# A change to a kernel

A Trainium2 kernel in raw Bass. Each change is traced through the code before it is run; then its result is given, and at the end why.

## The inputs

From the reference program:

~~~python
D_MODEL = 1024
BATCH = 1
SEQ = 1024
DEPTH = 2
N_META = 16
N_A_LAYERS = DEPTH // 2
N_B_LAYERS = DEPTH - N_A_LAYERS
POOL_WINDOWS = (2, 4, 8, 16)
N_POOL_GROUPS = len(POOL_WINDOWS)
POOL_GROUP_DIM = D_MODEL // N_POOL_GROUPS
HEAD_DIM = 64
N_Q_HEADS = D_MODEL // HEAD_DIM
N_KV_HEADS = max(1, N_Q_HEADS // 8)
GROUP = N_Q_HEADS // N_KV_HEADS
ATTN_DIM = N_Q_HEADS * HEAD_DIM
KV_DIM = N_KV_HEADS * HEAD_DIM
WINDOW = 128
BLOCK = 128
N_BUCKETS = 32
MAX_DISTANCE = 128
D_FF = (((8 * D_MODEL + 2) // 3 + 255) // 256) * 256
EPS = 1e-6
PAD_FRONT = (-N_META) % BLOCK
DEPTH_2 = 1
D_MIX = D_MODEL
D_A = D_MIX // 2
D_B = D_MIX - D_A
HEAD_A = 64
G_A = D_A // HEAD_A
HEAD_B = 64
H_B = D_B // HEAD_B
CHUNK = 128
DECAY_RANK = 64
ICLR_RANK = 64
LN_EPS = 1e-5
GN_EPS = 64e-5
ALPHA = (2 * DEPTH_2) ** 0.25
BETA = (8 * DEPTH_2) ** -0.25
N_COLS_A = 3 * D_A
N_COLS_B = 4 * D_B + DECAY_RANK + ICLR_RANK
N_COLS = N_COLS_A + N_COLS_B
_drawn_inputs = setup_inputs
def setup_inputs(seed=0):
    out = dict(first_inputs(seed))
    for name, value in second_inputs(seed + 1).items():
        if name != "x":
            out[name + "_2"] = value
    return out
def setup_inputs(seed=0):
    import zlib
    import numpy as np
    out = dict(_drawn_inputs(seed))
    spreads = {}
    factors = {'b_k': 24.984,
     'b_q': 3.522,
     'sinks': 8.0,
     'ln_v_g_2': 6.254,
     'ln_v_b_2': 28.554,
     'w_up_2': 4.854,
     'k_k_2': 25.876,
     'gn_g_2': 8.0,
     'gn_b_2': 42.921,
     'ln_b_2': 2.858,
     'b_spatial_2': 3.606}
    for name, (base, spread) in spreads.items():
        noise = np.random.default_rng([zlib.crc32(name.encode()), seed]).standard_normal(out[name].shape)
        drawn = base * np.exp(spread * noise) if base else spread * noise
        out[name] = __import__('jax').numpy.asarray(drawn.astype(out[name].dtype))
    for name, factor in factors.items():
        out[name] = (out[name] * factor).astype(out[name].dtype)
    return out
~~~

## The kernel

This version passes the check below. Parts that the changes do not touch are left out, as marked.

~~~python
import concourse.bass as bass
from concourse import mybir
from contextlib import ExitStack, contextmanager
from itertools import count, groupby
f32 = mybir.dt.float32
f32r = mybir.dt.float32r
ALU = mybir.AluOpType
ACT = mybir.ActivationFunctionType
P = 128
D = 1024
KC = D // P
SEQ = 1024
META = 16
NT = SEQ // P
# ... lines 15 to 19 left out
HEADS = 16
# ... lines 21 to 29 left out
C_BAND = C_ID + P
C_PREV = C_BAND + 4 * P
C_MBAND = C_PREV + 4 * META
C_MPREV = C_MBAND + 4 * META
C_HOT = C_MPREV + 4 * META
# ... lines 35 to 45 left out
C_END = C_TRIU64 + P // 2
# ... lines 47 to 50 left out
CHUNK = 64
DA = 512
# ... lines 53 to 125 left out
        self.nc, self.ctx, self.ins, self.out = nc, ctx, ins, out
        self.eps = self.sb(ctx, "eps", [P, 1])
        self.gains_kv = self.sb(ctx, "gains_kv", [P, KC])
        self.ident = self.sb(ctx, "identity", [P, P])
# ... lines 130 to 144 left out
        first = self.first[:, :].rearrange("p (k f) -> p k f", f=P)
        return [first[:, 2 * i:2 * i + 2] for i in range(2)]
    def sb(self, ctx, name, shape, dt=f32, side="left"):
        return ctx.enter_context(self.nc.sbuf_tensor(name, shape, dt, side=side))
    def ps(self, ctx, name, shape, dt=f32):
# ... lines 150 to 170 left out
    def alloc_x(self, ctx, name, tokens, side="left"):
# ... lines 172 to 183 left out
def pool_stage(b, fetch, residual, store, post_gain, pre_gain, bias):
# ... lines 185 to 189 left out
    with b.stage() as ctx:
# ... lines 191 to 197 left out
        scale = b.sb(ctx, "pool_scale_rows", [P, D])
# ... lines 199 to 213 left out
        def rows(t):
            return TILES_META[t][1]
        def cols(t):
            return slice(TILES_META[t][0], TILES_META[t][0] + TILES_META[t][1])
        def placed(x, t):
            if t == 0:
                return x.rearrange("p k (i w) -> p k i w", i=2)[:, :, :, 0:META // 2]
            at = P * (t - 1) + (META // 2 if t <= 4 else META)
# ... lines 222 to 230 left out
        with nc.Block() as block:
# ... lines 232 to 264 left out
            def _(pool):
# ... lines 266 to 269 left out
                for t in range(N):
# ... lines 271 to 273 left out
                    src = cst[0:rows(t), C_BAND:C_MBAND] if t else cst[0:META, C_MBAND:C_HOT]
# ... lines 275 to 423 left out
class Tail:
    STEPS = 5
    def __init__(self, b, ctx, name, tiles, residual, store, post_gain, pre_gain=None, modulate=None, cols=None,
                 ready=None, junk=None, tp=None, sole=False, loads=2, slots=2, lag_2=2, lag_h=3, lag_l=None):
# ... lines 428 to 439 left out
        self.scale = b.sb(ctx, name + "scale", [P, KC]) if modulate else None
# ... lines 441 to 615 left out
    def tensor(self, pe, t):
        s, r = self.s, self.tiles[t][1]
        src = self.b.Y[0:r, t] if self.modulate or self.diagonal else self.xn[0:r, t % 2]
# ... lines 619 to 637 left out
def strassen_ffn(b, fetch, name, layer, off, NS, make_tail, first_gain):
# ... lines 639 to 641 left out
    CUTS = ((0, 256, 256), (256, half, 0)) if off else ((0, half, 0),)
    N = NQ - 2
    R = 6
    BEFORE = 6
    HQ = HALF_Q
# ... lines 647 to 652 left out
    with b.stage() as ctx:
# ... lines 654 to 671 left out
        Y = b.Y[:, :, :].rearrange("p t d -> p (t d)")
# ... lines 673 to 680 left out
        def cache(j):
            x, at = (xh_flat, j) if j < in_h else (xl_flat, j - in_h)
# ... lines 683 to 685 left out
        s = {n: b.sem(ctx, name + n) for n in ("r0", "chi", "clo", "cls", "sv", "sh", "sl", "t", "hi", "lo", "prod", "cp", "c", "g1", "g2", "h", "chain",
                                               "hs", "mt", "first", "zs", "ad", "sum_a", "sum_b", "h2", "l2", "pd", "ev", "acc", "last", "meta", "strips", "msum", "mout")}
# ... lines 688 to 704 left out
        def group(g):
            at = 512 * NS * g + CUTS[0][2]
# ... lines 707 to 725 left out
        def src(q, upper, k):
# ... lines 727 to 735 left out
        ORDER = ("P2", "P1", "P5", "P6", "P3", "P7", "P4")
        steps = [(p, j) for p in ORDER for j in range(HQ)]
# ... lines 738 to 741 left out
        def loads(n):
            p, j = steps[n]
            ra, rb, ca, cb, kb = parts(n)
# ... lines 745 to 754 left out
        def sums(n):
            p = steps[n][0]
            ra, rb, ca, cb, kb = parts(n)
# ... lines 758 to 790 left out
        TOP = tuple(range(FIRST_TILE, FIRST_TILE + 4))
        AT = P7_FIRST + AHEAD + 1
        act_first = {AT + 3 * i: t for i, t in enumerate(TOP)}
# ... lines 794 to 807 left out
        with nc.Block() as block:
# ... lines 809 to 951 left out
            def _(pool):
                if off:
# ... lines 954 to 961 left out
                    def pair(m):
# ... lines 963 to 1084 left out
                        act.wait_ge(s["pd"], tile_done(first, t))
# ... lines 1086 to 1122 left out
                        act.wait_ge(s["pd"], tile_done(LAST, k))
# ... lines 1124 to 1132 left out
            def _(dve):
# ... lines 1134 to 1159 left out
                s1, s3, s4 = (sx_plain[:, n, 1, :, 0:half] for n in range(3))
# ... lines 1161 to 1186 left out
                    dve.tensor_tensor(low[par][:, PIECES_LO[n]], raw[par][:, PIECES_LO[n]], high[par][:, PIECES_HI[n]].bitcast(f32), ALU.subtract).then_inc(s["lo"], 1)
                def at(m, par):
                    return (16 * (m + 1) if par == 0 else 16 * (m + 2), 16 * (m + 2), 16 * (m + 2))
# ... lines 1190 to 1301 left out
                        dve.wait_ge(s["pd"], tile_done(first, t))
# ... lines 1303 to 1335 left out
                            dve.tensor_tensor(b.first_low[:, :], b.first[:, :], b.first_high[:, :].bitcast(f32), ALU.subtract).then_inc(s["first"], 1)
# ... lines 1337 to 1356 left out
            def _(pe):
# ... lines 1358 to 1370 left out
                def meta_down(par, strip, first):
                    for x in range(2):
                        at = 32 * (strip + x)
# ... lines 1374 to 1478 left out
                for n in range(LAST):
# ... lines 1480 to 1498 left out
                        tile(n, t, bank[t], fresh, j == HQ - 1).then_inc(s["pd"], 1)
                    if off and n == 1:
                        meta_pair(N // 2 - 1)
                    if off and n == 7:
                        pe.wait_ge(s["strips"], 4)
                        for y in range(2):
                            if y:
                                pe.wait_ge(s["msum"], 2)
                            for x in range(2):
                                at = slice(32 * x + 64 * y, 32 * x + 64 * y + META)
# ... lines 1509 to 1533 left out
def project_features(b, fetch, name, chunks, small, evac_act, evac_dve=None, raws=3, guests=(), banks=4, within=False, ready_split=False):
# ... lines 1535 to 1545 left out
    def pair(i):
# ... lines 1547 to 1552 left out
        s = {n: b.sem(ctx, name + n) for n in ("r0", "r1", "r2", "small", "gained", "hi", "lo", "unit", "act", "dve")}
# ... lines 1554 to 1629 left out
                        dve.tensor_tensor(wL[:, 0, pair(i)], pieces[i], wH[:, 0, pair(i)].bitcast(f32), ALU.subtract).then_inc(s["lo"], 1)
# ... lines 1631 to 1637 left out
                    dve.tensor_tensor(wL[:, m % 2], raw[:, m % raws], wH[:, m % 2].bitcast(f32), ALU.subtract).then_inc(s["lo"], 1)
# ... lines 1639 to 1684 left out
def project_tokens(b, fetch, name, weights, parts, small, evac, on_act=False, slots=2, raws=3, make_tail=None, order=None, side=None, ready_split=False):
# ... lines 1686 to 1688 left out
    with b.stage() as ctx:
# ... lines 1690 to 1693 left out
        s = {n: b.sem(ctx, name + n) for n in ("r0", "r1", "r2", "k1", "small", "hi", "lo", "left", "unit", "out")}
        src = weights.rearrange("(k p) f -> p k f", p=P)
# ... lines 1696 to 1773 left out
                                dve.tensor_tensor(wL[:, 0, j], lone[j], wH[:, 0, j].bitcast(f32), ALU.subtract).then_inc(s["lo"], 1)
                            continue
                        dve.wait_ge(s["hi"], i + 2 - BEGIN)
                        dve.tensor_tensor(wL[:, c % slots, k:k + 2], raw[:, i % raws], wH[:, c % slots, k:k + 2].bitcast(f32), ALU.subtract).then_inc(s["lo"], 1)
# ... lines 1778 to 1837 left out
class BiasTable:
    W = 3 * P
    COPIES = 16
# ... lines 1841 to 1854 left out
    def sync_table(self, sp, t):
        if t < P // self.COPIES:
            if t == 0:
                sp.wait_ge(self.s_ge, 1)
            rows = self.g[:, :].rearrange("h (o w) -> h o w", o=1).broadcast_to([HEADS, self.COPIES, self.W])
# ... lines 1860 to 1874 left out
class BiasGuest(Guest):
# ... lines 1876 to 1879 left out
    def sync(self, sp, m):
        W = BiasTable.W
# ... lines 1882 to 1890 left out
class AdaGuest(Guest):
    def __init__(self, b, ctx, rows, end):
        self.b, self.rows, self.end = b, rows, end
        Y = b.Y[:, :, :].rearrange("p t d -> p (t d)")
# ... lines 1895 to 2237 left out
class GateGuest(Guest):
    ORDER = [16] + list(range(4, 8)) + list(range(0, 4)) + list(range(8, 16))
# ... lines 2240 to 2346 left out
    def vector(self, dve, m):
        s, gp, cols, PB = self.s, self.gp, self.cols, self.PB
        if m == 2:
            dve.wait_ge(s["in"], 176)
            dve.tensor_scalar(cols[:, 4], cols[:, 2], -1.0, 1.0, ALU.mult, ALU.add).then_inc(s["cols"], 1)
        if 2 <= m < 6:
            c = m - 2
            dve.wait_ge(s["pair"], c + 1)
            for h in range(2):
                dve.tensor_tensor(self.lw[:, 2 * c + h], gp[:, 2 * h], self.w0, ALU.add).then_inc(s["added"], 1)
# ... lines 2357 to 2362 left out
        if 3 <= m < 7:
# ... lines 2364 to 2372 left out
            dve.scalar_tensor_tensor(PB[:, 4 + c], PB[:, 4 + c], cols[:, 4, c:c + 1], self.part, ALU.mult, ALU.add).then_inc(s["key"], 1)
        if 6 <= m < 10:
# ... lines 2375 to 2377 left out
            kk = PB[:, 12 + c]
            dve.tensor_tensor(kk.rearrange("p (j t) -> p j t", j=4), kk.rearrange("p (j t) -> p j t", j=4), gp[:, 0:4, 0:256], ALU.mult).then_inc(s["kk"], 1)
            dve.wait_ge(s["kk"], c + 1)
            dve.scalar_tensor_tensor(self.a[:, c], self.a[:, c], -1.0, kk, ALU.mult, ALU.mult).then_inc(s["ab"], 1)
# ... lines 2382 to 2388 left out
        if 9 <= m < 13:
            c = m - 9
            if c == 0:
                dve.wait_ge(s["pair"], 4)
# ... lines 2393 to 2396 left out
            dve.scalar_tensor_tensor(self.staged[c % 2], PB[:, c], cols[:, 3, c:c + 1], PB[:, 4 + c], ALU.mult, ALU.mult).then_inc(s["rk"], 1)
    def tensor(self, pe, m):
        s, gp = self.s, self.gp
        if 2 <= m < 6:
# ... lines 2401 to 2410 left out
            mm.then_inc(s["pair"], 1)
# ... lines 2412 to 2419 left out
        if 6 <= m < 10:
            c = m - 6
            pe.wait_ge(s["rn"], c + 1)
            if c:
                pe.wait_ge(s["kk"], c)
# ... lines 2425 to 2431 left out
        if 10 <= m < 14:
            c = m - 10
            pe.wait_ge(s["rk"], c + 1)
            pe.wait_ge(s["kk"], 4)
# ... lines 2436 to 2440 left out
def recurrent_inputs(b, PB, tris, out_a, bonus_out, gate_out):
    ins = b.ins
    with b.stage() as ctx:
        W = SEQ + 1
# ... lines 2445 to 2451 left out
        def evac_act(act, m, n, c0, w, bank, s_dve, u):
            if not started:
                started.append(1)
                act.activation(shifted[:, :, 0:1], mu[:, 0:2].rearrange("p (a o) -> p a o", o=1), ACT.Copy, scale=0.0).then_inc(s_zero, 1)
# ... lines 2456 to 2470 left out
class Marks:
    def __init__(self, sem, names):
        self.sem, self.names, self.n = sem, names, 0
    def mark(self, ins, name):
        assert self.names[self.n % len(self.names)] == name, (self.names[self.n % len(self.names)], name)
        self.n += 1
        ins.then_inc(self.sem, 1)
    def wait(self, eng, t, name):
        if t >= 0:
            eng.wait_ge(self.sem, t * len(self.names) + self.names.index(name) + 1)
def recurrence_stage(b, PB, kk, ab, lw, tris, later):
    nc, ins = b.nc, b.ins
    H = CHUNK
    LV = 6
    HL = 2 * (LV - 1)
    r, k, v = (PB[:, 4 * i:4 * i + 4] for i in range(3))
    with b.stage() as ctx:
# ... lines 2488 to 2505 stand in the diff
        inv = b.ps(ctx, "inv_ps", [P, 2, 2, 512])
        wk = b.ps(ctx, "work_ps", [P, 2, 512])
        ch = b.ps(ctx, "chain_ps", [P, 512])
        yp = b.ps(ctx, "y_ps", [P, 512])
        center = b.sb(ctx, "center", [P, H])
        s_in, s_c, s_cen, s_later = (b.sem(ctx, "rec_" + n) for n in ("in", "const", "center", "later"))
# ... lines 2512 to 2531 stand in the diff
            return slice(H * i, H * (i + 1))
        def at(e, q):
            return rows(q if e == 0 else 1 - q)
        def tok(t):
            return slice(P * t, P * (t + 1))
        def chunk(t, q):
            return slice(P * t + H * q, P * t + H * (q + 1))
        def head(e, c):
            return slice(4 * H * e + H * c, 4 * H * e + H * (c + 1))
        def halves_of(x):
            return x.rearrange("p (e g x) -> p e g x", e=2, g=2)
# ... lines 2543 to 2553 stand in the diff
            return inv[:, g].rearrange("p e (s x) -> p (e s) x", s=4)[:, 0:8:5]
        def slot(t, l):
            return (t * (LV - 1) + l - 1) % 2
        with nc.Block() as block:
            @block.sync
            def _(sp):
                src = ins["cst"][:, C_TRIX64:C_END].rearrange("p (l t) -> p l t", t=H)
                for i in range(2):
                    sp.dma_start(cst[:, :, i], src).then_inc(s_in, 16)
                for dst, kept in later:
                    sp.dma_start(dst, kept).then_inc(s_later, 16)
# ... lines 2565 to 2567 left out
            def _(pool):
                pool.memset(S[:, :, :], 0.0).then_inc(s_c, 1)
                pool.wait_ge(s_in, 32)
                pool.tensor_scalar(center[:, :], cst[:, 1, 0], -1.0 / HD, None, ALU.add).then_inc(s_cen, 1)
                def other(t, l):
                    da.wait(pool, t, "lt1")
# ... lines 2574 to 2578 left out
                def start(t):
                    da.wait(pool, t, "xm")
                    pi.mark(pool.tensor_tensor(turned(t), turned(t), wide(eye), ALU.add), "eye")
                    other(t, 1)
                start(0)
                for t in range(NT):
                    for l in range(2, LV):
                        other(t, l)
                    if t + 1 < NT:
                        start(t + 1)
            @block.scalar
            def _(act):
                def exps(t, names):
# ... lines 2592 to 2614 stand in the diff
                    if h >= 2:
                        px.wait(act, t, f"x{h - 2}")
# ... lines 2617 to 2676 stand in the diff
                    po.wait(dve, t - 2, f"u{LV - 1}")
                    half(t, 0, "lt")
                    pd.wait(dve, t - 3, "y1")
                    read(t, 0, "rb")
                def half(t, e, n):
                    m = trix.rearrange("p (o c x) -> p o c x", o=1, c=2).broadcast_to([P, 2, 2, H])
                    src = parts(1)[:, :, 0] if e == 0 else wk[:, 1, 0:4 * H].rearrange("p (g c x) -> p g c x", g=2, c=2)
                    da.mark(dve.tensor_tensor(LT[:, t % 2, :, e].rearrange("p g (c x) -> p g c x", c=2), src, m, ALU.mult), n)
                def read(t, i, n):
                    src = wk[:, :, :].rearrange("p e (c i x) -> p i e c x", c=4, i=2)[:, 0]
                    m = cst[:, 2 + LV, 0:1].rearrange("p o (u x) -> p o u x", u=1).broadcast_to([P, 2, 4, H])
                    da.mark(dve.tensor_tensor(RBK[:, t % 3, i].rearrange("p (e c x) -> p e c x", e=2, c=4), src, m, ALU.mult), n)
                def odd(t):
                    pa.wait(dve, t, "ab1")
                    half(t, 1, "lt1")
                def keys(t):
                    pa.wait(dve, t, "ak")
                    pm.wait(dve, t - 1, "mv")
                    src = wk[:, :, :].rearrange("p e (c i x) -> p i e c x", c=4, i=2)[:, 1]
                    m = cst[:, 0, 0:1].rearrange("p o (u x) -> p o u x", u=1).broadcast_to([P, 2, 4, H])
                    da.mark(dve.tensor_tensor(AK[:, :].rearrange("p (e c x) -> p e c x", e=2, c=4), src, m, ALU.mult), "ak")
                    read(t, 1, "rk")
                def added(t, h):
# ... lines 2700 to 2720 stand in the diff
                    decayed(0, n)
                dve.wait_ge(s_in, 32)
                decayed(0, "rt")
# ... lines 2724 to 2729 stand in the diff
                        if h < 2:
                            if t:
# ... lines 2732 to 2778 stand in the diff
                                mm = both(ab, t, e, c, q)
                    pa.mark(mm, "ab")
                def inner_odd(t):
                    da.wait(pe, t, "rb")
                    for c in range(4):
                        for q in range(2):
                            mm = pe.matmul(wk[rows(q), 1, H * c:H * (c + 1)], ab[rows(1), c, chunk(t, q)], kk[rows(1), c, chunk(t, q)], start=True, stop=True)
                    pa.mark(mm, "ab1")
                def keys(t):
                    if t:
                        am.wait(pe, t - 1, "mv")
                    da.wait(pe, t, "lt1")
                    for c in range(4):
                        for q in range(2):
                            for e in range(2):
                                mm = both(k, t, e, c, q)
                    pa.mark(mm, "ak")
                def inverse_start(t):
                    pi.wait(pe, t, "eye")
                    da.wait(pe, t, "rk")
                    for c in range(4):
                        for q in range(2):
                            for e in range(2):
# ... lines 2802 to 2816 stand in the diff
                    if h >= 2:
                        dl.wait(pe, t, f"a{h - 2}")
                    else:
                        aa.wait(pe, t, "xi")
                        dl.wait(pe, t - 1, f"a{h + HL - 2}")
                    for cc in range(2):
                        c, o = 2 * g + cc, slice(H * cc, H * (cc + 1))
                        for q in range(2):
                            for e in range(2):
                                mm = pe.matmul(inv[at(e, q), g, e, P * e + H * cc:P * e + H * (cc + 1)], Uo[rows(q), slot(t, l), g, e, o], Xi(t, e, c, q), start=True, stop=True)
                    pp.mark(mm, f"p{h}")
                def update(t, h):
                    l, g = 1 + h // 2, h % 2
                    al.wait(pe, t, f"m{h}")
                    for cc in range(2):
                        c, o = 2 * g + cc, slice(H * cc, H * (cc + 1))
                        if l < LV - 1:
                            for q in range(2):
                                for e in range(2):
                                    x0 = 0 if e else P
                                    pe.matmul(inv[rows(q), g, e, x0 + H * cc:x0 + H * (cc + 1)], XT(t, e, c, q), mid[at(e, q), g, e, o], start=True, stop=True)
                        for q, e in ((0, 0), (1, 0), (1, 1), (0, 1)):
                            mm = pe.matmul(inv[at(e, q), g, 0, (2 + e) * P + H * cc:(2 + e) * P + H * (cc + 1)], mid[at(e, q), g, e, o], XT(t, e, c, q), start=True, stop=True)
                    px.mark(mm, f"x{h}")
                def values(t):
# ... lines 2842 to 2929 stand in the diff
                        if more:
                            if h == 3:
                                inner(t + 1)
                            if h == 4:
                                inner_odd(t + 1)
                            if h == 6:
                                keys(t + 1)
# ... lines 2937 to 2943 stand in the diff
                            values(t)
                        if t < NT:
                            product(t, h)
                        if h:
                            if t < NT:
                                update(t, h - 1)
                        elif t:
                            update(t - 1, HL - 1)
def recurrent_output(b, PB, bv, later, joined, gates):
    nc, ins = b.nc, b.ins
    y, gated = PB[:, 0:4], PB[:, 12:16]
    with b.stage() as ctx:
# ... lines 2956 to 2971 left out
        with nc.Block() as block:
# ... lines 2973 to 2982 left out
            def _(pool):
                pool.memset(eps[:, :], 64e-5).then_inc(s["eps"], 1)
                for i in range(8):
                    c, t = sl(i)
                    pool.wait_ge(s["aff"], i + 1)
                    pool.tensor_tensor(y[:, c, t], y[:, c, t], bv[:, c, t], ALU.add).then_inc(s["sum"], 1)
# ... lines 2989 to 3003 left out
            def _(act):
# ... lines 3005 to 3008 left out
                for i in range(2):
                    act.wait_ge(s["mm"], i + 1)
                    act.activation(sd[:, i, 0], pp[0:8, i], ACT.Sqrt, bias=eps[0:8, :], scale=1.0 / HD).then_inc(s["act"], 1)
                act.wait_ge(s["in"], 64)
                for i in range(8):
                    c, t = sl(i)
                    act.wait_ge(s["dve"], i + 1)
                    act.activation(y[:, c, t], y[:, c, t], ACT.Identity, bias=cols[:, 1, c:c + 1], scale=cols[:, 0, c:c + 1]).then_inc(s["aff"], 1)
# ... lines 3017 to 3034 left out
def join_stage(b, PB, a):
    nc = b.nc
    gate = PB[:, 12:16]
    with b.stage() as ctx:
        tp = b.ps(ctx, "join_tp", [P, 2, 4, P])
        s_tp, s_h, s_l, s_gh, s_gl = (b.sem(ctx, "join_" + n) for n in ("tp", "h", "l", "gh", "gl"))
        with nc.Block() as block:
# ... lines 3042 to 3050 left out
            def _(act):
                for t in range(NT):
                    if t % 2 == 0:
                        c = t // 2
                        act.activation(b.XH[:, 4 + c], gate[:, c], ACT.Copy).then_inc(s_gh, 1)
                    act.wait_ge(s_tp, t + 1)
                    act.activation(b.XH[:, 0:4, P * t:P * (t + 1)], tp[:, t % 2], ACT.Copy).then_inc(s_h, 1)
# ... lines 3058 to 3067 left out
class FinalTail:
# ... lines 3069 to 3071 left out
    def __init__(self, b, ctx, x, out, ready):
# ... lines 3073 to 3079 left out
        self.mv = b.sb(ctx, "fin_mv", [P, NT, 2])
        self.sd = b.sb(ctx, "fin_sd", [P, 3, NT])
        self.s = {n: b.sem(ctx, "fin_" + n) for n in ("x0", "x1", "x2", "gb", "eps", "z", "st", "mv", "sd", "rs", "shift", "c", "n", "o", "out")}
# ... lines 3083 to 3142 left out
def second_block(b, x4, ada_rows, right, early):
# ... lines 3144 to 3148 left out
    left = ExitStack()
    PB = b.sb(left, "PB", [P, NB, SEQ])
# ... lines 3151 to 3155 left out
    with ExitStack() as ctx:
        bv = b.sb(ctx, "bonus_in", [P, 4, SEQ])
        kk, ab = PB[:, 12:16], b.Y[:, 0:4]
# ... lines 3159 to 3209 left out
~~~

## The check

Each version is built for the chip and then run in the instruction-level simulator with its race detector on. The run must end, and the outputs must be finite and agree with the reference within bounds. A version can fail by a data race, a semaphore race, a deadlock, NaN or inf, wrong values, a read of memory that it has not written, or a refusal by the build. The simulator fills memory that was never written with NaN and refuses most reads of bytes that still belong to an earlier tile. The race detector takes semaphore waits and drains, with what follows from them, as order. Queue order serves between TensorE's matmuls and transposes, except in the row-tile case below; on another engine it does not order a compute instruction's write after an earlier compute instruction's read, whatever the distance. It also counts as data races, when nothing orders them, two engines on one PSUM bank and 32-partition quadrant, reads included; two matmuls from different row tiles of one tiling mode into one bank and quadrant; and two Pool instructions in which different Q7 cores both read or both write the same 16 partitions, the cores being counted from each operand's start partition. A wait on an engine's compute instruction covers its earlier compute instructions. Most reads of SBUF or PSUM bytes last written under another tensor's name are refused, padding included.

## Change 1, to the kernel above

~~~diff
--- before.py
+++ after.py
@@ -2488,18 +2488,17 @@
         cst = b.sb(ctx, "masks", [P, 3 + LV, 2, H])
         trix, eye, triu = (cst[:, i].rearrange("p a t -> p (a t)") for i in (0, 1, 2 + LV))
         lvl = [cst[:, 2 + l].rearrange("p a t -> p (a t)") for l in range(LV)]
-        ein = b.sb(ctx, "ein", [P, 3, 4, P])
+        ein = b.sb(ctx, "ein", [P, 4, 4, P])
         ex = PB[:, 16].rearrange("p (a c t) -> p a c t", a=2, c=4)
-        T = b.sb(ctx, "tokens_first", [P, 3, 4, DA])
+        T = b.sb(ctx, "tokens_first", [P, 3, 3, DA])
         LT = b.sb(ctx, "LT", [P, 2, 2, 2, P])
         AK = b.sb(ctx, "AK", [P, DA])
         RBK = b.sb(ctx, "RBK", [P, 3, 2, DA])
-        XX = b.sb(ctx, "XX", [P, 2, 2, 4, P])
+        XX = b.sb(ctx, "XX", [P, 3, 2, 4, P])
         Uo = b.sb(ctx, "Uo", [P, 2, 2, 2, P])
         mid = b.sb(ctx, "mid", [P, 2, 2, P])
         MV = b.sb(ctx, "MV", [P, DA])
-        WT = b.sb(ctx, "WT", [P, 2, 4, H])
-        UU = b.sb(ctx, "UU", [P, DA])
+        R = b.sb(ctx, "R", [P, DA])
         SA = b.sb(ctx, "SA", [P, DA])
         S = b.sb(ctx, "S", [P, 4, H])
         Sx = b.sb(ctx, "Sx", [P, 4, H])
@@ -2512,20 +2511,24 @@
         def marks(name, names):
             return Marks(b.sem(ctx, "rec_" + name), names)
         halves = range(HL)
-        pa = marks("pe_pre", ["cum", "ab", "ab1", "ak", "tx", "tab", "tkv"])
+        pu = marks("pe_cum", ["cum"])
+        pa = marks("pe_pre", ["ab", "ab1", "ak", "tx", "tab", "tkv"])
         pp = marks("pe_p", [f"p{h}" for h in halves])
         px = marks("pe_x", [f"x{h}" for h in halves])
         pm = marks("pe_mv", ["mv"])
-        pw = marks("pe_w", ["wt", "uu"])
-        pd = marks("pe_chain", ["ys0", "sa0", "st0", "sa1", "ys1", "y0", "st1", "y1"])
-        aa = marks("act_pre", ["eex", "eneg", "ein", "xi", "tab", "tkv"])
+        pf = marks("pe_first_odd", ["first"])
+        pd = marks("pe_chain", ["ys0", "r0", "sa0", "st0", "r1", "ys1", "sa1", "y0", "st1", "y1"])
+        ae = marks("act_exps", ["eex", "eneg", "ein"])
+        aa = marks("act_pre", ["xi", "tab", "tkv"])
         al = marks("act_mid", [f"m{h}" for h in halves])
         am = marks("act_mv", ["mv"])
-        aw = marks("act_w", ["wt", "uu"])
+        asa = marks("act_sa", ["sa00", "sa01", "sa10", "sa11"])
+        af = marks("act_first", ["abk", "v"])
         ad = marks("act_y", ["y"])
-        da = marks("dve_pre", ["at", "bt", "kt", "rt", "xm0", "xm", "lt", "rb", "lt1", "ak", "rk"])
+        dk = marks("dve_decayed", ["at", "bt", "kt", "rt"])
+        da = marks("dve_pre", ["xm0", "xm", "lt", "rb", "lt1", "ak", "rk"])
         dl = marks("dve_add", [f"a{h}" for h in halves])
-        dd = marks("dve_chain", ["sa00", "sa01", "sx0", "s0", "sa10", "sa11", "sx1", "s1"])
+        dd = marks("dve_chain", ["r00", "r01", "sx0", "s0", "r10", "r11", "sx1", "s1"])
         po = marks("pool_u", [f"u{l}" for l in range(1, LV)])
         pi = marks("pool_eye", ["eye"])
         def rows(i):
@@ -2543,11 +2546,13 @@
         def wide(m):
             return m.rearrange("p (o u t) -> p o u t", o=1, u=1).broadcast_to([P, 2, 2, P])
         def turned(t):
-            return XX[:, t % 2, :, 1:3]
+            return XX[:, t % 3, :, 1:3]
         def XT(t, e, c, q):
-            return XX[at(e, q), t % 2, c // 2, 1 + e, H * (c % 2):H * (c % 2 + 1)]
+            return XX[at(e, q), t % 3, c // 2, 1 + e, H * (c % 2):H * (c % 2 + 1)]
         def Xi(t, e, c, q):
-            return XX[rows(q), t % 2, c // 2, 3 * e, H * (c % 2):H * (c % 2 + 1)]
+            return XX[rows(q), t % 3, c // 2, 3 * e, H * (c % 2):H * (c % 2 + 1)]
+        def TF(t, i, e, c, q):
+            return T[at(e, q), (t - (e == 1 and q == 0)) % 3, i, head(e, c)]
         def parts(i):
             return wk[:, :, :].rearrange("p e (g c i x) -> p i g e c x", g=2, c=2, i=2)[:, i]
         def products(g):
@@ -2592,23 +2597,31 @@
                     cum = wk[:, :, :].rearrange("p q (c x t) -> p x q c t", c=4, x=2)
                     out = lambda x: x.rearrange("p c (q t) -> p q c t", q=2)
                     for n in names:
-                        pa.wait(act, t, "cum")
+                        pu.wait(act, t, "cum")
                         if n == "eex":
-                            da.wait(act, t - 1, "kt")
-                            aa.mark(act.activation(out(ex[:, 0]), cum[:, 1], ACT.Exp), n)
+                            dk.wait(act, t - 1, "kt")
+                            ae.mark(act.activation(out(ex[:, 0]), cum[:, 1], ACT.Exp), n)
                         elif n == "eneg":
-                            aa.mark(act.activation(out(ex[:, 1]), cum[:, 0], ACT.Exp, scale=-1.0), n)
+                            ae.mark(act.activation(out(ex[:, 1]), cum[:, 0], ACT.Exp, scale=-1.0), n)
                         else:
-                            dd.wait(act, t - 3, "s1")
-                            aa.mark(act.activation(out(ein[:, t % 3]), cum[:, 0], ACT.Exp), n)
+                            dd.wait(act, t - 4, "s1")
+                            ae.mark(act.activation(out(ein[:, t % 4]), cum[:, 0], ACT.Exp), n)
                 def inverse_start(t):
                     pa.wait(act, t, "tx")
                     px.wait(act, t - 2, f"x{HL - 1}")
-                    aa.mark(act.activation(XX[:, t % 2, :, 0:4:3], wk[:, :, 0:4 * H].rearrange("p e (g x) -> p g e x", g=2), ACT.Copy), "xi")
-                def tokens(t, i, n):
+                    aa.mark(act.activation(XX[:, t % 3, :, 0:4:3], wk[:, :, 0:4 * H].rearrange("p e (g x) -> p g e x", g=2), ACT.Copy), "xi")
+                def tokens(t, n):
                     pa.wait(act, t, n)
-                    pd.wait(act, t - 3, "y1")
-                    aa.mark(act.activation(T[:, t % 3, i:i + 2].rearrange("p i (e x) -> p i e x", e=2), wk[:, :, :].rearrange("p e (i x) -> p i e x", i=2), ACT.Copy), n)
+                    pd.wait(act, t - 2, "y0")
+                    if n == "tab":
+                        out, src = T[:, t % 3, 0].rearrange("p (e x) -> p e x", e=2), wk[:, :, 0:4 * H]
+                    else:
+                        out, src = T[:, t % 3, 1:3].rearrange("p i (e x) -> p i e x", e=2), wk[:, :, :].rearrange("p e (i x) -> p i e x", i=2)
+                    aa.mark(act.activation(out, src, ACT.Copy), n)
+                def first_odd():
+                    pf.wait(act, 0, "first")
+                    af.mark(act.activation(T[rows(1), 2, 0:2, 4 * H:8 * H], yp[rows(1), :].rearrange("p (i x) -> p i x", i=2), ACT.Copy), "abk")
+                    af.mark(act.activation(T[rows(1), 2, 2, 4 * H:8 * H], ch[rows(1), 0:4 * H], ACT.Copy), "v")
                 def middle(t, h):
                     g = h % 2
                     pp.wait(act, t, f"p{h}")
@@ -2617,60 +2630,62 @@
                     else:
                         px.wait(act, t - 1, f"x{h + HL - 2}")
                     al.mark(act.activation(mid[:, g], products(g), ACT.Copy), f"m{h}")
-                def turned_state(t):
-                    pw.wait(act, t, "wt")
-                    pd.wait(act, t - 1, "sa1")
-                    aw.mark(act.activation(WT[:, :, :, :].rearrange("p q c t -> p q (c t)"), wk[:, :, 0:4 * H], ACT.Copy), "wt")
-                    pw.wait(act, t, "uu")
-                    dd.wait(act, t - 1, "sa11")
-                    aw.mark(act.activation(UU[:, :], ch[:, :], ACT.Copy), "uu")
+                def applied(t, q):
+                    pd.wait(act, t, f"sa{q}")
+                    pd.wait(act, t - 1, "y1")
+                    for e in range(2):
+                        o, x = at(e, q), slice(4 * H * e, 4 * H * (e + 1))
+                        asa.mark(act.activation(SA[o, x], ch[o, x], ACT.Copy), f"sa{q}{e}")
                 def kept(t):
                     pd.wait(act, t, "y1")
                     ad.mark(act.activation(r[:, :, tok(t)], yp[:, :].rearrange("p (c t) -> p c t", c=4), ACT.Copy), "y")
                 exps(0, ("eex", "eneg", "ein"))
+                exps(1, ("eex", "eneg", "ein"))
                 inverse_start(0)
-                tokens(0, 0, "tab")
-                tokens(0, 2, "tkv")
+                tokens(0, "tab")
+                tokens(0, "tkv")
+                first_odd()
                 for t in range(NT + 1):
                     more = t + 1 < NT
                     for h in halves:
-                        if h == 0 and more:
-                            exps(t + 1, ("eex", "eneg"))
-                        if h == 1 and more:
-                            exps(t + 1, ("ein",))
+                        if h == 0 and t + 2 < NT:
+                            exps(t + 2, ("eex", "eneg"))
+                        if h == 1 and t + 2 < NT:
+                            exps(t + 2, ("ein",))
                         if h == 2 and t:
-                            turned_state(t - 1)
+                            applied(t - 1, 0)
+                        if h == 5 and t:
+                            applied(t - 1, 1)
                         if h == 5 and t < NT:
                             pm.wait(act, t, "mv")
-                            pw.wait(act, t - 1, "uu")
+                            dd.wait(act, t - 1, "r11")
                             am.mark(act.activation(MV[:, :], wk[:, 0], ACT.Copy), "mv")
                         if h == 7 and more:
                             inverse_start(t + 1)
                         if h == 8 and more:
-                            tokens(t + 1, 0, "tab")
-                        if h == 9:
-                            if t:
-                                kept(t - 1)
-                            if more:
-                                tokens(t + 1, 2, "tkv")
+                            tokens(t + 1, "tab")
+                        if h == 8 and t:
+                            kept(t - 1)
+                        if h == 9 and more:
+                            tokens(t + 1, "tkv")
                         if t < NT:
                             middle(t, h)
             @block.vector
             def _(dve):
                 def decayed(t, n):
                     if n == "at":
-                        aa.wait(dve, t, "eex")
-                        da.mark(dve.tensor_tensor(kk[:, :, tok(t)], kk[:, :, tok(t)], ex[:, 0], ALU.mult), n)
+                        ae.wait(dve, t, "eex")
+                        dk.mark(dve.tensor_tensor(kk[:, :, tok(t)], kk[:, :, tok(t)], ex[:, 0], ALU.mult), n)
                     elif n == "rt":
-                        aa.wait(dve, t, "ein")
-                        da.mark(dve.tensor_tensor(r[:, :, tok(t)], r[:, :, tok(t)], ein[:, t % 3], ALU.mult), n)
+                        ae.wait(dve, t, "ein")
+                        dk.mark(dve.tensor_tensor(r[:, :, tok(t)], r[:, :, tok(t)], ein[:, t % 4], ALU.mult), n)
                     else:
                         x = ab if n == "bt" else k
-                        aa.wait(dve, t, "eneg")
-                        da.mark(dve.tensor_tensor(x[:, :, tok(t)], x[:, :, tok(t)], ex[:, 1], ALU.mult), n)
+                        ae.wait(dve, t, "eneg")
+                        dk.mark(dve.tensor_tensor(x[:, :, tok(t)], x[:, :, tok(t)], ex[:, 1], ALU.mult), n)
                 def masked(t):
                     pa.wait(dve, t, "ab")
-                    pw.wait(dve, t - 2, "uu")
+                    pd.wait(dve, t - 3, "sa1")
                     for e in range(2):
                         m = lvl[0].rearrange("p (o c x) -> p o c x", o=1, c=2).broadcast_to([P, 2, 2, H])
                         da.mark(dve.tensor_tensor(turned(t)[:, :, e].rearrange("p g (c x) -> p g c x", c=2), parts(1)[:, :, e], m, ALU.mult), "xm" if e else "xm0")
@@ -2700,21 +2715,20 @@
                     g = h % 2
                     px.wait(dve, t, f"x{h}")
                     lo, hi = (1, 3) if h // 2 == LV - 2 else (0, 4)
-                    x = XX[:, t % 2, g, lo:hi].rearrange("p s x -> p (s x)")
+                    x = XX[:, t % 3, g, lo:hi].rearrange("p s x -> p (s x)")
                     dl.mark(dve.tensor_tensor(x, x, inv[:, g].rearrange("p e x -> p (e x)")[:, P * (1 + lo):P * (1 + hi)], ALU.add), f"a{h}")
-                def applied(t, q):
-                    pd.wait(dve, t, f"sa{q}")
-                    aw.wait(dve, t, "uu")
-                    pd.wait(dve, t - 1, "y1")
+                def received(t, q):
+                    pd.wait(dve, t, f"r{q}")
+                    am.wait(dve, t, "mv")
                     for e in range(2):
                         o, x = at(e, q), slice(4 * H * e, 4 * H * (e + 1))
-                        dd.mark(dve.tensor_tensor(SA[o, x], ch[o, x], UU[o, x], ALU.add), f"sa{q}{e}")
+                        dd.mark(dve.tensor_tensor(R[o, x], ch[o, x], MV[o, x], ALU.add), f"r{q}{e}")
                 def stepped(t, q):
                     pd.wait(dve, t, f"st{q}")
                     pd.wait(dve, t, "ys1" if q else "ys0")
                     dd.mark(dve.tensor_tensor(Sx[:, :, :], S[:, :, :], ch[:, 0:4 * H].rearrange("p (c t) -> p c t", c=4), ALU.add), f"sx{q}")
                     dd.wait(dve, t, f"sx{q}")
-                    d = ein[:, t % 3, :, H * q + H - 1:H * q + H].broadcast_to([P, 4, H])
+                    d = ein[:, t % 4, :, H * q + H - 1:H * q + H].broadcast_to([P, 4, H])
                     dd.mark(dve.tensor_tensor(S[:, :, :], Sx[:, :, :], d, ALU.mult), f"s{q}")
                 dve.wait_ge(s_c, 1)
                 for n in ("at", "bt", "kt"):
@@ -2724,6 +2738,8 @@
                 masked(0)
                 odd(0)
                 keys(0)
+                for n in ("at", "bt", "kt", "rt"):
+                    decayed(1, n)
                 for t in range(NT + 1):
                     more = t + 1 < NT
                     for h in halves:
@@ -2732,47 +2748,45 @@
                                 added(t - 1, HL + h - 2)
                         elif t < NT:
                             added(t, h - 2)
-                        if h == 0 and more:
-                            decayed(t + 1, "at")
-                        if h == 1 and more:
-                            decayed(t + 1, "bt")
-                        if h == 2 and more:
-                            decayed(t + 1, "kt")
-                            decayed(t + 1, "rt")
+                        if h == 1 and t:
+                            received(t - 1, 0)
+                        if t + 2 < NT:
+                            for n in (("at",), ("bt",), ("kt", "rt"))[h] if h < 3 else ():
+                                decayed(t + 2, n)
                         if h == 3:
                             if t:
-                                applied(t - 1, 0)
+                                stepped(t - 1, 0)
                             if more:
                                 masked(t + 1)
                         if h == 4:
                             if t:
-                                stepped(t - 1, 0)
+                                received(t - 1, 1)
                             if more:
                                 odd(t + 1)
-                        if h == 5 and t:
-                            applied(t - 1, 1)
+                        if h == 6 and t:
+                            stepped(t - 1, 1)
                         if h == 6 and more:
                             keys(t + 1)
-                        if h == 7 and t:
-                            stepped(t - 1, 1)
             @block.tensor
             def _(pe):
                 def cum(t):
-                    if t:
-                        aa.wait(pe, t - 1, "tkv")
+                    if t == 1:
+                        ae.wait(pe, 0, "ein")
+                    else:
+                        aa.wait(pe, t - 2, "tkv")
                     for c in range(4):
                         for q in range(2):
                             mm = pe.matmul(wk[:, q, P * c:P * (c + 1)], lw[rows(q), t, P * c:P * (c + 1)], tris[rows(q)].rearrange("p a t -> p (a t)"), start=True, stop=True)
-                    pa.mark(mm, "cum")
+                    pu.mark(mm, "cum")
                 def both(left, t, e, c, q):
                     pair = PB[rows(e), c:c + 13:12, chunk(t, q)]
                     return pe.matmul(wk[at(e, q), e, 2 * H * c:2 * H * (c + 1)], left[rows(e), c, chunk(t, q)], pair, start=True, stop=True)
                 def inner(t):
-                    da.wait(pe, t, "rt")
-                    if t >= 2:
-                        aw.wait(pe, t - 2, "wt")
+                    dk.wait(pe, t, "rt")
+                    if t + 1 < NT:
+                        ae.wait(pe, t + 1, "ein")
                     else:
-                        aa.wait(pe, t, "ein")
+                        aa.wait(pe, t - 1, "tkv")
                     for c in range(4):
                         for q in range(2):
                             for e in range(2):
@@ -2802,15 +2816,26 @@
                                 o = H * c
                                 mm = pe.matmul(wk[rows(q), e, o:o + H], XT(t, e, c, q), cst[at(e, q), 1, 0], start=True, stop=True)
                     pa.mark(mm, "tx")
-                def turn(t, pair, n):
+                def turn(t, srcs, n):
                     aa.wait(pe, t, "xi" if n == "tab" else "tab")
-                    da.wait(pe, t, "kt")
+                    dk.wait(pe, min(t + 1, NT - 1), "kt")
                     for c in range(4):
-                        for i, src in enumerate(pair):
-                            for q in range(2):
-                                for e in range(2):
-                                    mm = pe.matmul(wk[at(e, q), e, 4 * H * i + H * c:4 * H * i + H * (c + 1)], src[rows(e), c, chunk(t, q)], center[rows(e), :] if src is v else b.ident[rows(e), rows(e)], start=True, stop=True)
+                        for i, src in enumerate(srcs):
+                            for e in range(2):
+                                x0 = P * t + H * e
+                                out = wk[:, e, 4 * H * i + H * c:4 * H * i + H * (c + 1)]
+                                if e == 1 and t == NT - 1:
+                                    mm = pe.matmul(out[rows(0)], src[rows(1), c, x0:x0 + H], center[rows(1), :] if src is v else b.ident[rows(1), rows(1)], start=True, stop=True)
+                                elif src is v:
+                                    mm = pe.matmul(out, src[rows(e), c, x0:x0 + P], center[rows(e), :], start=True, stop=True)
+                                else:
+                                    mm = pe.transpose(out, src[rows(e), c, x0:x0 + P], b.ident[rows(e), rows(e)])
                     pa.mark(mm, n)
+                def turn_first_odd():
+                    for c in range(4):
+                        for src, out in ((ab, yp[rows(1), H * c:H * (c + 1)]), (k, yp[rows(1), 4 * H + H * c:4 * H + H * (c + 1)]), (v, ch[rows(1), H * c:H * (c + 1)])):
+                            mm = pe.matmul(out, src[rows(1), c, 0:H], center[rows(1), :] if src is v else b.ident[rows(1), rows(1)], start=True, stop=True)
+                    pf.mark(mm, "first")
                 def product(t, h):
                     l, g = 1 + h // 2, h % 2
                     po.wait(pe, t, f"u{l}")
@@ -2842,88 +2867,80 @@
                     da.wait(pe, t, "ak")
                     aa.wait(pe, t, "tkv")
                     da.wait(pe, min(t + 1, NT - 1), "lt1")
-                    if t == NT - 1:
-                        aw.wait(pe, t - 1, "wt")
+                    if t == 0:
+                        af.wait(pe, 0, "v")
                     for c in range(4):
                         for q in range(2):
                             for e in range(2):
-                                mm = pe.matmul(wk[at(e, q), 0, head(e, c)], AK[at(e, q), head(e, c)], T[at(e, q), t % 3, 3, head(e, c)], start=True, stop=True)
+                                mm = pe.matmul(wk[at(e, q), 0, head(e, c)], AK[at(e, q), head(e, c)], TF(t, 2, e, c, q), start=True, stop=True)
                     pm.mark(mm, "mv")
-                def closed(t):
-                    dl.wait(pe, t, f"a{HL - 1}")
-                    if t + 2 < NT:
-                        aa.wait(pe, t + 2, "ein")
-                    elif t + 1 < NT:
-                        aa.wait(pe, t + 1, "tkv")
-                    else:
-                        am.wait(pe, t, "mv")
-                    for c in range(4):
-                        for q in range(2):
-                            for e in range(2):
-                                mm = pe.matmul(wk[rows(e), q, H * c:H * (c + 1)], T[at(e, q), t % 3, 0, head(e, c)], XT(t, e, c, q), start=True, stop=True)
-                    pw.mark(mm, "wt")
-                    am.wait(pe, t, "mv")
-                    dd.wait(pe, t - 1, "sx1")
-                    for c in range(4):
-                        for q in range(2):
-                            for e in range(2):
-                                mm = pe.matmul(ch[at(e, q), head(e, c)], XT(t, e, c, q), MV[at(e, q), head(e, c)], start=True, stop=True)
-                    pw.mark(mm, "uu")
                 def chain(t, n):
                     q = int(n[-1]) if n[-1] in "01" else 0
                     if n in ("ys0", "ys1"):
                         if q:
                             dd.wait(pe, t, "s0")
                         else:
+                            if t == 0:
+                                af.wait(pe, 0, "v")
                             ad.wait(pe, t - 1, "y")
                             dd.wait(pe, t - 1, "s1")
-                            da.wait(pe, t, "rt")
+                            dk.wait(pe, t, "rt")
                         for c in range(4):
                             for e in range(2):
                                 mm = pe.matmul(yp[rows(e), P * c + H * q:P * c + H * (q + 1)], S[rows(e), c], r[rows(e), c, chunk(t, q)],
                                                start=(q == 0 and c == 0), stop=False, skip_group_check=True)
-                    elif n in ("sa0", "sa1"):
-                        aw.wait(pe, t, "uu")
+                    elif n in ("r0", "r1"):
                         if q:
                             dd.wait(pe, t, "s0")
                         else:
                             dd.wait(pe, t - 1, "s1")
                         for c in range(4):
                             for e in range(2):
-                                mm = pe.matmul(ch[at(e, q), head(e, c)], WT[rows(e), q, c], S[rows(e), c], start=True, stop=True)
+                                mm = pe.matmul(ch[at(e, q), head(e, c)], kk[rows(e), c, chunk(t, q)], S[rows(e), c], start=True, stop=True)
+                    elif n in ("sa0", "sa1"):
+                        dl.wait(pe, t, f"a{HL - 1}")
+                        dd.wait(pe, t, f"r{q}1")
+                        for c in range(4):
+                            for e in range(2):
+                                mm = pe.matmul(ch[at(e, q), head(e, c)], XT(t, e, c, q), R[at(e, q), head(e, c)], start=True, stop=True)
                     elif n in ("st0", "st1"):
-                        dd.wait(pe, t, f"sa{q}1")
+                        asa.wait(pe, t, f"sa{q}1")
                         for c in range(4):
-                            for i, right in ((2, T[:, t % 3, 3]), (1, SA)):
+                            for i in (1, 0):
                                 for e in range(2):
-                                    mm = pe.matmul(ch[rows(e), H * c:H * (c + 1)], T[at(e, q), t % 3, i, head(e, c)], right[at(e, q), head(e, c)], start=(i == 2), stop=(i == 1))
+                                    right = TF(t, 2, e, c, q) if i else SA[at(e, q), head(e, c)]
+                                    mm = pe.matmul(ch[rows(e), H * c:H * (c + 1)], TF(t, i, e, c, q), right, start=(i == 1), stop=(i == 0))
                     else:
                         da.wait(pe, t, "rk")
-                        dd.wait(pe, t, "sx1" if q else "sa01")
+                        if q:
+                            dd.wait(pe, t, "sx1")
+                        else:
+                            asa.wait(pe, t, "sa01")
                         for c in range(4):
-                            for i, left in ((0, SA), (1, T[:, t % 3, 3])):
+                            for i in range(2):
                                 for e in range(2):
-                                    mm = pe.matmul(yp[rows(e), P * c + H * q:P * c + H * (q + 1)], left[at(e, q), head(e, c)], RBK[at(e, q), t % 3, i, head(e, c)],
+                                    left = TF(t, 2, e, c, q) if i else SA[at(e, q), head(e, c)]
+                                    mm = pe.matmul(yp[rows(e), P * c + H * q:P * c + H * (q + 1)], left, RBK[at(e, q), t % 3, i, head(e, c)],
                                                    start=False, stop=(i == 1), skip_group_check=True)
                     pd.mark(mm, n)
                 cum(0)
+                cum(1)
                 inner(0)
                 inner_odd(0)
                 keys(0)
                 pe.wait_ge(s_in, 32)
                 pe.wait_ge(s_c, 1)
                 inverse_start(0)
-                turn(0, (kk, ab), "tab")
+                turn(0, (ab,), "tab")
                 pe.wait_ge(s_cen, 1)
                 turn(0, (k, v), "tkv")
-                steps = {1: ("ys0",), 3: ("sa0",), 4: ("st0",), 5: ("sa1", "ys1"), 6: ("y0",), 7: ("st1",), 8: ("y1",)}
+                turn_first_odd()
+                steps = {0: ("ys0", "r0"), 2: ("sa0",), 3: ("st0",), 4: ("r1", "ys1"), 5: ("sa1", "y0"), 6: ("st1",), 7: ("y1",)}
                 for t in range(NT + 1):
                     more = t + 1 < NT
                     for h in halves:
-                        if h == 0 and more:
-                            cum(t + 1)
-                        if h == 2 and t:
-                            closed(t - 1)
+                        if h == 0 and t + 2 < NT:
+                            cum(t + 2)
                         if t:
                             for n in steps.get(h, ()):
                                 chain(t - 1, n)
@@ -2937,7 +2954,7 @@
                             if h == 7:
                                 inverse_start(t + 1)
                             if h == 8:
-                                turn(t + 1, (kk, ab), "tab")
+                                turn(t + 1, (ab,), "tab")
                             if h == 9:
                                 turn(t + 1, (k, v), "tkv")
                         if h == 5 and t < NT:
~~~

### Trace

1. Hunks in order.
 - Buffers: ein 3→4 slots, T 4→3 planes, XX 2→3 slots; WT and UU go, R comes.
 - Marks: cum, exps, decayed, first odd, ACT SA and R get their own semaphores.
 - Helpers: XX is indexed t % 3; TF reads T, with slot t-1 for e=1, q=0.
 - ACT: exps two tiles ahead, tokens reshaped, first_odd, applied moved here.
 - DVE: received replaces applied; decayed runs two ahead.
 - PE: cum two ahead, turn by 128-token blocks, turn_first_odd, closed removed, r0/r1 added, sa uses XT and R, new steps table.

2. Algebra. Before, SA was WTᵀ·S + UU with WT = T0ᵀ·XT and UU = XTᵀ·MV. Now r{q} gives kkᵀ·S, R adds MV, and `sa` multiplies by XT, which is the same product regrouped. Operand kk[rows(e)] meets S[rows(e)]; XT and R both sit on at(e, q). Shapes are 64×64 throughout.

3. Does TF find the right tokens? For e=1, `x0 = P*t + H`, so output rows 0-63 hold chunk (t,1) and rows 64-127 hold chunk (t+1,0). at(1,1)=rows(0) reads slot t; at(1,0)=rows(1) reads slot (t-1)%3. At t=0 that is slot 2, filled by first_odd: ab and k from yp columns 0:256 and 256:512, v from ch. At t=6 the source ends at 768+64+128=960. At t=7 only rows(0) is produced; ACT also copies rows 64-127 of bank 1, which hold older finite values (inverse_start for tab), and no tile 8 reads them. Plane numbers ab=0, k=1, v=2 agree with st's i in (1,0) and y's plane 2.

4. tokens(t) overwrites what was put in for t-3, read by values(t-3), by chain t-3 and, for q=0 only, by chain t-2 (st0, y0) and values(t-2). `pd.wait(act, t - 2, "y0")` lies after all of those in PE issue order. For t=2, y0(0) follows `af.wait(pe, 0, "v")`, covering the first_odd write too.

5. Transpose legality. Input [64,128], identity block [64,64] on the same rows, output [128,64] fp32 in wk. Row tile e writes only bank e. The last-tile matmul is also row tile 1 into bank 1. The Trainium skill's PSUM page gives an fp32 transpose no narrow-write problem. `ident[rows(1), rows(1)]` is a diagonal block.

6. wk hand-offs. Preamble: cum(1) waits ein(0), inner(0) waits ein(1). Trip t: cum(t+2) waits aa tkv(t), the last wk reader; inner(t+1) waits ein(t+2), behind eex and eneg. At t=6, inner(7) has no cum(8) before it and waits tkv(6) instead. values(t) waits lt1(t+1), or at t=7 lt1(7) with tkv(7). keys(t+1) waits am mv(t); inverse_start waits rk; tab waits xi; tkv waits tab. Dropping the wt wait is harmless, since closed no longer writes wk.

7. Is turn reading decayed data? It reads tokens of t+1 in ab and k, and `dk.wait(pe, min(t + 1, NT - 1), "kt")` covers bt and kt. In the preamble decayed(1) follows keys(0) on DVE, whose PE half precedes turn. At trip t, turn(t+1) needs kt(t+2), done at h=2. No later decay touches those tokens.

8. ex and ein. eex(t) waits kt(t-1), covering at, bt and kt; eneg follows it. ein slot t%4 waits s1(t-4), last reader of that slot. Trip 2 writes ein(4) and needs s1(0), made in trip 1 at h=6.

9. XX with three slots. masked(t) waits sa1(t-3), now the last XT reader of that slot; xi(t) waits x9(t-2), after PE's dl waits for t-3. XX(t-1) stays whole while trip t performs sa0 at h=2 and sa1 at h=5.

10. ch: r0 waits s1(t-1); r0 is read before sa0 through r01; sa0 is copied before st0 through sa01; st0 is read before r1 through s0; r1→r11→sa1→sa11→st1. Suspicion: r1 for e=0 is row tile 0 into rows 64-127 and sa1 is row tile 1 into the same quadrants. `dd.wait(pe, t, f"r{q}1")` orders them. yp: y0, ys0, ys1 share row tile e per output half; y1 uses the opposite tile and waits sx1, which waited st1, issued after y0. Next ys0 waits ad y. turn_first_odd used row tile 1 into rows 64-127 of yp and ch, and af v stands before both ys0(0) and r0(0). ys0 c=0 starts each half, so old bits clear.

11. R, SA, MV, S, Sx. R parts for q=0 and q=1 are disjoint; rewriting waits r0(t+1), issued after sa0(t). SA waits y1(t-1). MV waits r11(t-1). S is rewritten after st{q}, behind r{q} and ys{q}. Sx rewrite on DVE follows st, which follows sa and a PE wait on a later DVE r mark, so the earlier read is covered, not just queued.

12. Deadlock, trip t. h0: PE cum, ys0, r0; ACT exps. h1: DVE a9 then r01. h2: PE sa0; ACT sa01 before middle 2. h3: PE st0, inner; DVE s0, masked. h4: PE r1, ys1, inner_odd; DVE r11, lt1. h5: PE sa1, y0, mv; ACT sa11, MV. h6: PE st1, keys; DVE s1, keys. h7: PE y1. h8: ACT tab, kept. Each wait points to an earlier or same slot already issuable. `update(t-1, 9)` at h0 precedes DVE a9 at h1, and sa0 at h2 follows. Trip 8 drains chain 7 with no missing producer.

13. Mark orders: PE r0 before sa0, ys1 before sa1, matching the list; DVE r00,r01,sx0,s0,r10,r11,sx1,s1 matches; aa is xi, tab, tkv; da begins at xm0. All assertions hold. Hidden Pool lines are unaltered.

14. Space: ein +2048, T −6144, XX +4096, WT −2048: net −2048 bytes. PSUM remains 4+2+1+1 banks. DVE received has one PSUM input; both SBUF and PSUM operands share partitions.

15. Forecast. The riskiest new access is the shared T slot, read one tile later for e=1, q=0; `pd.wait(act, t - 2, "y0")` closes it. The ch row-tile switch is closed by r11. Nothing printed leads to a failure, so a pass is expected.

Verdict before the run: it passes the check (chance of passing: 87 in 100).

### Result

The version passed the check. It also gave the right result on a Trainium2 chip.

## Why change 1 passed

A near version deadlocked:

~~~text
DeadlockException: Deadlock detected!
simulate(): machine quiescent with 50 timeline(s) still parked — deadlock:
  core 0 I-16844: parked on SemWait { wait: SyncWait { sync_type: semaphore, id: 127, ant_name: Some("rec_pe_p"), wait_mode: sem_ge_imm, wait_value: Some(2), wait_reg: None }, receive_overhead_ns: 35 }
  core 0 I-16995: parked on SemWait { wait: SyncWait { sync_type: semaphore, id: 125, ant_name: Some("rec_pe_cum"), wait_mode: sem_ge_imm, wait_value: Some(3), wait_reg: None }, receive_overhead_ns: 4 }
[cut]
~~~

From that version to this one:

~~~diff
--- before.py
+++ after.py
@@ -2774,5 +2774,5 @@
                         ae.wait(pe, 0, "ein")
                     else:
-                        aa.wait(pe, t - 1, "tkv")
+                        aa.wait(pe, t - 2, "tkv")
                     for c in range(4):
                         for q in range(2):
~~~

PE is an in-order queue, so a wait at the head of a trip must not name anything that needs PE work issued after it. Trip t opens with `cum(t + 2)`, two tiles ahead. Its guard on the work banks is `aa.wait(pe, t - 2, "tkv")`, which inside that call means tkv(t). PE issued `turn(t, (k, v), "tkv")` for that tile at h=9 of trip t-1, or in the preamble for tile 0, and ACT copied it before its own trip t.

The near version has `t - 1` there. At trip 0, `cum(2)` then waits for tkv(1), value 6 of the act_pre marks. ACT's copy needs PE's `turn(1, (k, v), "tkv")`, which stands at h=9 behind `cum(2)`. The message fits: the wait for `rec_pe_cum` at 3 is the one for cum(2), likely ACT's `exps(2, ...)`. The wait for `rec_pe_p` at 2 is for p1, behind the stalled PE; its waiter is likely on an engine whose lines are left out.

The looser wait is also enough for the data: tkv(t) is the last read of `wk` before trip t. The cycle is read from the code; the printed part of the message fits it but does not show PE's own wait.

The trace in hindsight. Step 6 decided it with "cum(t+2) waits aa tkv(t), the last wk reader", and step 12 placed cum at h0 among waits already issuable. It did not spell out that tkv(t) belongs to trip t-1, h=9. Step 15 named the T slot as the riskiest access, while the near version broke at cum.

Step 1 has one slip without effect on the verdict: R gets no semaphore of its own, since its marks r00 to r11 take the place of the old sa marks in `dve_chain`. No other false step was found. The recount gives 960 for the source end, a net of −2048 bytes, and 4+2+1+1 PSUM banks.

Step 13 rests partly on left-out Pool lines, and steps 9 and 12 also need them for XX and progress. The passing run settles those doubts for the simulator. The chip run shows a right result there.

To carry over. When a software pipeline is deepened by one tile, recompute the tile index inside every wait of the moved call, and check that neither its producer nor anything the producer needs is issued later on the same in-order queue.
